# A change to a kernel

A Trainium2 kernel in raw Bass. Each change is traced through the code before it is run; then its result is given, and at the end why.

## The inputs

From the reference program:

~~~python
D_MODEL = 1024
BATCH = 1
SEQ = 1024
DEPTH = 1
CONV_WIDTH = D_MODEL // 2
CONV_K = 3
N_HEADS = 4
HEAD_DIM = D_MODEL // 16
V_DIM = 2 * HEAD_DIM
ATTN_WIDTH = N_HEADS * V_DIM
N_BRANCH = 2
D_FF = 4 * D_MODEL
Q_BLOCK = 128
EPS = 1e-6
IN_WIDTH = 3 * CONV_WIDTH + 3 * ATTN_WIDTH + N_BRANCH * D_MODEL
kernel_name = "hybrid_shortconv_diffattn_alibi_encoder"
_drawn_inputs = setup_inputs
def setup_inputs(seed: int = 0) -> dict:
    key = jax.random.key(seed)
    ks = jax.random.split(key, 12)
    f32 = jnp.float32
    n = lambda k, shp: jax.random.normal(k, shp, dtype=f32)
    return {
        "x": n(ks[0], (BATCH, SEQ, D_MODEL)),
        "w_in": n(ks[1], (DEPTH, D_MODEL, IN_WIDTH)) * D_MODEL ** -0.5,
        "b_gate": 0.01 * n(ks[2], (DEPTH, N_BRANCH, D_MODEL)),
        "conv_w": n(ks[3], (DEPTH, CONV_K, CONV_WIDTH)) * CONV_K ** -0.5,
        "w_conv_out": n(ks[4], (DEPTH, CONV_WIDTH, D_MODEL)) * CONV_WIDTH ** -0.5,
        "lambda_qk": 0.1 * n(ks[5], (DEPTH, 4, HEAD_DIM)),
        "subln_g": 1.0 + 0.02 * n(ks[6], (DEPTH, V_DIM)),
        "w_attn_out": n(ks[7], (DEPTH, ATTN_WIDTH, D_MODEL)) * ATTN_WIDTH ** -0.5,
        "w_o": n(ks[8], (DEPTH, D_MODEL, D_MODEL)) * D_MODEL ** -0.5,
        "norm_g": 1.0 + 0.02 * n(ks[9], (DEPTH, 4, D_MODEL)),
        "w_ff1": n(ks[10], (DEPTH, D_MODEL, D_FF)) * D_MODEL ** -0.5,
        "w_ff2": n(ks[11], (DEPTH, D_FF, D_MODEL)) * D_FF ** -0.5,
    }
def setup_inputs(seed=0):
    import zlib
    import numpy as np
    out = dict(_drawn_inputs(seed))
    spreads = {}
    factors = {'b_gate': 8.0, 'subln_g': 5.575}
    for name, (base, spread) in spreads.items():
        noise = np.random.default_rng([zlib.crc32(name.encode()), seed]).standard_normal(out[name].shape)
        drawn = base * np.exp(spread * noise) if base else spread * noise
        out[name] = __import__('jax').numpy.asarray(drawn.astype(out[name].dtype))
    for name, factor in factors.items():
        out[name] = (out[name] * factor).astype(out[name].dtype)
    return out
~~~

## The kernel

This version passes the check below. Parts that the changes do not touch are left out, as marked.

~~~python
from contextlib import ExitStack
import concourse.bass as bass
from concourse import mybir
ALU = mybir.AluOpType
ACT = mybir.ActivationFunctionType
F32 = mybir.dt.float32
F32R = mybir.dt.float32r
P = 128
D = 1024
S = 1024
KT = D // P
TT = S // P
HALF = 512
NH = S // HALF
CONV_K = 3
CT = D // 2 // P
HEADS = 4
HD = D // 16
QB = S // P
FF = 4 * D
FFC = 4
CHUNKS = FF // P // FFC
EPS = 1e-6
LAM_INIT = 0.8 - 0.6
SCALE = HD ** -0.5
SLOPES = [2.0 ** (-8.0 * (h + 1) / HEADS) for h in range(HEADS)]
RING = 2
PAR_G = 0
PAR_B = PAR_G + 4 * KT
PAR_C = PAR_B + 2 * KT
PAR_S = PAR_C + CONV_K * CT
NPAR = PAR_S + 1
COL_H, COL_B, COL_C = 0, CT * P, 2 * CT * P
COL_Q = 3 * CT * P
COL_K = COL_Q + HEADS * P
COL_V = COL_K + HEADS * P
COL_G = COL_V + HEADS * P
def steps(text):
    return [(word[:-1], int(word[-1])) for word in text.split()]
TURN = steps("C7 q0 O0 q1 T7 TL7 k0 AV1 k1 v0 O1 v1 S0 h0 VT0 X0 M0 C0 h1 S1 X1 T0 M1 TL0 C1 c0 S2 X2 T1 M2 "
             "TL1 C2 c1 S3 X3 b0 T2 M3 TL2 C3 b1 S4 X4 g0 T3 M4 TL3 C4 g1 AV0 S5 X5 T4 M5 TL4 C5 g2 S6 X6 T5 "
             "M6 TL5 C6 g3 S7 X7 T6 M7 TL6")
FROM_LAST_HEAD = steps("C7 O0 T7 TL7 AV1 O1")
FIRST_TURN = [x for x in TURN if x not in FROM_LAST_HEAD]
AFTER = [steps("C7 g0 O0 g1 T7 TL7 ZS0 g2 AV1 ZS1 g3 O1 ZS2"), steps("ZS3 OS0 g0 OS1 g1 OS2 g2 OS3 g3")]
PANELS = ["q", "k", "v", "h", "c", "b", "g"]
GATE_PANELS = 2
HEAD_PANELS = len(PANELS) - 1 + GATE_PANELS
HEAD_UNITS = 2 * HEAD_PANELS
GATE_TURNS = 2 * KT // GATE_PANELS
TB = {x: n for n, x in enumerate([x for x in FIRST_TURN if x[0] in ("VT", "T", "AV", "O")]
                                 + [x for x in FROM_LAST_HEAD if x[0] in ("T", "AV", "O")])}
TB_USES = len(TB)
def laced(units, side):
    return [x for n, unit in enumerate(units) for x in [unit] + side.get(n, [])]
def half_chunk(c, h):
    return [("F1", c, h, j) for j in range(FFC)] + [("F2", c, h, k) for k in range(KT)]
def panel_ends(items):
    return [x for x in items if x[0] in ("W", "F1") or x[0] == "F2" and x[3] % 2 == 1]
def mid_norms(h, first_u, per_unit):
    side = {n: [] for n in range(first_u + KT // per_unit)}
    side[0] = [("MS", h)]
    for n in range(KT // 2 + 1):
        if n > 0:
            side[n + 1] += [("Q", h, 2 * n - 2), ("Q", h, 2 * n - 1)]
        side[n + 1] += [("R", h, 2 * n), ("R", h, 2 * n + 1)] if n < KT // 2 else [("HS", h)]
    for n in range(KT):
        side[first_u + n // per_unit].append(("U", h, n))
    return side
MIDDLE = (laced([("W", n) for n in range(KT)], mid_norms(0, KT - 2, 4))
          + laced(half_chunk(0, 0), mid_norms(1, 2 * KT - 8, 2)) + half_chunk(0, 1))
TILES_HALF = TT // NH
LAST = CHUNKS - 1
def end_norms():
    side = {n: [] for n in range(FFC + KT)}
    for n in range(KT // 2 + 1):
        side[n] += [("YQ", 0, k) for k in (2 * n - 2, 2 * n - 1) if n > 0]
        side[n] += [("YS", 0, k) for k in (2 * n, 2 * n + 1) if n < KT // 2]
    side[4] += [("YN", 0)]
    for k in range(KT):
        side[5 + k // 4].append(("Y", 0, k))
        side[FFC + k] += ([("YQ", 1, k - 1)] if k > 0 else []) + [("YS", 1, k)]
    for t in range(TILES_HALF):
        side[(7, 8, 10, 11)[t]].append(("YT", 0, t))
    return side
END = (half_chunk(LAST, 0) + laced(half_chunk(LAST, 1), end_norms()) + [("YQ", 1, KT - 1), ("YN", 1)]
       + [("Y", 1, k) for k in range(KT)])
FF_BANKS = (0, 1, 6, 7)
RES_BANKS = (2, 3, 5)
SUM_BANK = 4
PASSES = ((0, 0), (0, 1), (1, 0))
def unit_of(i, kind, n, after=False):
    if after:
        return i * (2 * GATE_PANELS) + (2 * HEADS * (len(PANELS) - 1) + n)
    return i * HEAD_UNITS + (2 * PANELS.index(kind) + n)
def panel_of(i, kind, n, after=False, ahead=0):
    per, first = (GATE_PANELS, HEADS * (len(PANELS) - 1)) if after else (HEAD_PANELS, PANELS.index(kind))
    j = first + n // 2 + ahead
    return i * per + j, j % RING, i * (per // RING) + j // RING
def tb_use(i, kind, n):
    return (i - ((kind, n) in FROM_LAST_HEAD)) * TB_USES + TB[kind, n]
def one(ap, i):
    return ap[:, bass.ds(i, 1)].rearrange("p o c -> p (o c)")
def build(nc, x, w_in, b_gate, conv_w, w_conv_out, lambda_qk, subln_g, w_attn_out, w_o, norm_g,
          w_ff1, w_ff2, out):
    ctx = ExitStack()
    def sb(name, shape, dt=F32, scope=None):
        return (scope or ctx).enter_context(nc.sbuf_tensor(name, shape, dt))
    def sem(name):
        return ctx.enter_context(nc.semaphore(name))
    with ctx:
        act_hl = [sb("act_hi", [P, KT, S], F32R), sb("act_lo", [P, KT, S], F32R)]
        w_raw = [sb(f"w_raw{s}", [P, KT, P]) for s in range(RING)]
        w_hl = [[sb(f"w_hi{s}", [P, KT, P], F32R), sb(f"w_lo{s}", [P, KT, P], F32R)] for s in range(RING)]
        ident = sb("ident", [P, P])
        ones = sb("ones", [P, P])
        par = sb("par", [P, NPAR + 2])
        gate_bias = sb("gate_bias", [P, GATE_PANELS])
        stats = sb("stats", [P, 2 * TT])
        small = sb("small", [P, 20])
        staging = [sb(f"staging{s}", [P, HALF]) for s in range(2)]
        dev = sb("dev", [P, HALF])
        neg_lam = par[:, NPAR:NPAR + 1]
        sub_gain = par[:, NPAR + 1:NPAR + 2]
        neg_max, exp_sum, recip = small[:, 0:2], small[:, 2:4], small[:, 4:6]
        weight2, eps, spare, maxima = small[:, 6:7], small[:, 7:8], small[:, 8:9], small[:, 10:12]
        dots, dot_exp, lam_diff = small[:, 12:14], small[:, 14:16], small[:, 16:17]
        with ExitStack() as scope:
            z = sb("z", [P, CT, S], scope=scope)
            o = sb("o", [P, HEADS, S], scope=scope)
            with ExitStack() as loop_scope:
                table = sb("alibi", [P, 2 * S - P], scope=loop_scope)
                inner = sb("inner", [P, S + 2], scope=loop_scope)
                with ExitStack() as s1:
                    xn = sb("xn", [P, TT, D], scope=s1)
                    xsq = [sb(f"xsq{s}", [P, D], scope=s1) for s in range(2)]
# ... lines 137 to 148 left out
                z_hl = [sb("z_hi", [P, CT, S], F32R, s3), sb("z_lo", [P, CT, S], F32R, s3)]
                o_hl = [sb("o_hi", [P, HEADS, S], F32R, s3), sb("o_lo", [P, HEADS, S], F32R, s3)]
                gate_in = [sb(f"gate_in{s}", [P, 2, HALF], scope=s3) for s in range(2)]
                prod = [sb(f"prod{s}", [P, HALF], scope=s3) for s in range(3)]
        m = sb("m", [P, KT, S])
        with ExitStack() as s4:
            x2 = sb("x2", [P, TT, D], scope=s4)
        acc = sb("acc", [P, NH, KT, HALF])
        relu = [sb(f"relu{s}", [P, HALF]) for s in range(2)]
        sq = [sb(f"sq{s}", [P, HALF]) for s in range(2)]
        rstd = sb("rstd", [P, HALF])
        with ExitStack() as s5:
            ssq = [sb(f"ssq{s}", [P, HALF], scope=s5) for s in range(NH)]
        ost0 = sb("ost0", [P, D])
        with ExitStack() as s6:
            f_hl = [sb("f_hi", [P, FFC, S], F32R, s6), sb("f_lo", [P, FFC, S], F32R, s6)]
        ost1 = [sb(f"ost1_{t}", [P, D]) for t in range(TILES_HALF)]
        psum = ctx.enter_context(nc.psum_tensor("psum", [P, 8, HALF], F32))
        SB, TBK = 2, 6
        gates = nc.dram_tensor("gates_scratch", [2, KT, P, S], F32, kind="Internal").ap()
# ... lines 169 to 196 left out
        gate_stored = [sem(f"gate_stored{s}") for s in range(2)]
# ... lines 198 to 212 left out
        o_scaled = sem("o_scaled")
# ... lines 214 to 218 left out
        merge_steps = sem("merge_steps")
        merged_ready = sem("merged_ready")
        wo_done = sem("wo_done")
        m_ready = sem("m_ready")
        msq_ready = sem("m_squares_ready")
        msq_added = sem("m_squares_added")
        x2_landed = sem("x2_landed")
        msum_done = sem("m_sums_done")
        dev_ready = sem("deviations_ready")
        rstd_ready = sem("rstd_ready")
        res_done = sem("residual_transposed")
        m_scaled = sem("m_scaled")
        h_sum_ready = sem("residual_added")
        sq_ready = sem("squares_ready")
        sq_summed = sem("squares_summed")
        u2_scaled = sem("u2_scaled")
        u2_hi = sem("u2_hi")
        u2_ready = sem("u2_ready")
        ff_done = sem("ff_done")
# ... lines 238 to 253 left out
        P_BR = HEADS * (len(PANELS) - 1) + 2 * KT
        P_WO = P_BR + KT
        P_FF = P_WO + NH * KT
        FF_PANELS = FFC + KT // 2
        P_LOOP = P_FF + (NH - 1) * FF_PANELS
        P_END = P_LOOP + (LAST + NH) * FF_PANELS
        GATE_UNITS = 2 * GATE_PANELS
        FF1_UNITS, FF2_UNITS = NH * FFC, NH * KT
        FF_UNITS = FF1_UNITS + FF2_UNITS
        BANKS = len(FF_BANKS)
# ... lines 264 to 266 left out
        half_cols = [slice(h * HALF, (h + 1) * HALF) for h in range(NH)]
        def wait(eng, semaphore, value):
            if not isinstance(value, int) or value > 0:
                eng.wait_ge(semaphore, value)
        def ff_panel(c, h, kind, n):
            return (P_FF if c == 0 else P_LOOP + LAST * FF_PANELS) + h * FF_PANELS + (n if kind == "F1" else FFC + n // 2)
        block = ctx.enter_context(nc.Block())
        @block.sync
        def _(sp):
            def load(panel, slot, *pairs):
                wait(sp, w_split, panel - (RING - 1))
                for dst, src in pairs:
                    sp.dma_start(dst, src).then_inc(w_landed[slot], 32 // len(pairs))
            def w_in_panel(panel, slot, column):
                load(panel, slot, (w_raw[slot][:], w_in_t.rearrange("p k (b c) -> p k b c", c=P)
                                   [:, :, bass.ds(column, 1)].rearrange("p k b c -> p k (b c)")))
            def head_panels(i, js):
                columns = [i + col // P for col in (COL_Q, COL_K, COL_V, COL_H, COL_C, COL_B)]
                columns += [i * GATE_PANELS + (COL_G // P + g) for g in range(GATE_PANELS)]
                for j in js:
                    w_in_panel(i * HEAD_PANELS + j, j % RING, columns[j])
# ... lines 288 to 297 left out
            def branch_load(i, j, panel):
                cols = bass.ds(i * (RING * P) + j * P, P)
                load(panel, j, (w_raw[j][:, 0:CT], w_co_t[:, :, cols]), (w_raw[j][:, CT:KT], w_ao_t[:, :, cols]))
            def w_o_load(i, j, panel):
                load(panel, j, (w_raw[j][:], w_o_t[:, :, bass.ds(i * (RING * P) + j * P, P)]))
            def branch_turn(i, next_load):
                for j in range(RING):
                    next_load(j)
                    for h in range(NH):
                        if isinstance(i, int):
                            sp.wait_ge(gate_stored[h], 16 * (KT + i * RING + j + 1))
                        sp.wait_ge(br_read, i * (4 * RING) + 4 * j + 2 * h + 2)
                        sp.dma_start(gate_in[h][:], gates[:, bass.ds(i * RING + j, 1), :, half_cols[h]]
                                     .rearrange("b o p c -> p (b o) c")).then_inc(gate_landed[h], 16)
# ... lines 312 to 330 left out
            def ff_panels(c, first):
                for j in range(FFC):
                    load(first + j, j % RING, (w_raw[j % RING][:], w1_t[:, :, bass.ds(c * (FFC * P) + j * P, P)]))
                for j in range(KT // 2):
                    slot = (FFC + j) % RING
                    load(first + (FFC + j), slot,
                         (w_raw[slot][:].rearrange("p (k d) c -> p k (d c)", d=2),
                          w2_t[:, bass.ds(c * FFC, FFC), j * 2 * P:(j + 1) * 2 * P]))
# ... lines 339 to 368 left out
            def add_squares(number, slot, h):
                pool.wait_ge(msq_ready, number + 1)
                pool.wait_ge(msq_added, number + 2)
                nc.gpsimd.tensor_tensor(ssq[h][:], ssq[h][:], relu[slot][:], ALU.add).then_inc(msq_added, 1)
# ... lines 373 to 387 left out
        def _(pe):
            pe.sem_inc(m_ready, 2)
            def product(bank, stat, moving, kts, last=None):
                terms = [(kt, a, b) for kt in kts for a, b in PASSES]
                for t, (kt, a, b) in enumerate(terms):
                    if last and t == len(terms) - len(PASSES):
                        pe.wait_ge(*last)
                    mm = nc.tensor.matmul(bank, stat(a, kt), moving(b, kt), start=(t == 0),
                                          stop=(t == len(terms) - 1))
                return mm
# ... lines 398 to 400 left out
            def turn_x(h):
                pe.wait_ge(xn_ready, (h + 1) * (TT // NH))
                for kt in range(KT):
                    n = h * KT + kt
                    wait(pe, u_ready, n - 3)
                    for t in range(4):
                        mm = nc.tensor.transpose(psum[:, SB + n % 4, t * P:(t + 1) * P],
                                                 xn[:, 4 * h + t, kt * P:(kt + 1) * P], ident[:])
                    mm.then_inc(xt_done, 1)
            def walk(i, steps, after=False):
                for kind, n in steps:
# ... lines 412 to 447 left out
                    elif kind in ("VT", "T"):
# ... lines 449 to 454 left out
                        for k in range(TT):
                            mm = nc.tensor.transpose(psum[:, TBK + k // 4, (k % 4) * P:(k % 4 + 1) * P],
                                                     src[:, k * P:(k + 1) * P], ident[:])
                        mm.then_inc(tb_done, 1)
                    elif kind == "AV":
                        pe.wait_ge(tb_free, tb_use(i, kind, n))
                        product(psum[:, TBK], lambda a, kt: v_hl[a][:, kt], lambda b, kt: at_hl[b][:, kt],
                                range(TT)).then_inc(tb_done, 1)
                    elif kind == "O":
                        pe.wait_ge(osq_ready, i * 2 + (n - 1))
                        pe.wait_ge(tb_free, tb_use(i, kind, n))
                        nc.tensor.matmul(psum[:, TBK], ones[:], dev[:], start=True, stop=True).then_inc(tb_done, 1)
            turn_x(0)
            pe.wait_ge(u_ready, KT)
# ... lines 469 to 475 left out
            walk(HEADS + 1, AFTER[1], True)
            pe.wait_ge(s_read, HEADS * QB)
            pe.wait_ge(tb_free, HEADS * TB_USES)
            pe.sem_inc(br_read, 4)
            with pe.Fori(HEADS + len(AFTER), GATE_TURNS) as i:
                walk(i, [("g", n) for n in range(GATE_UNITS)], True)
            pe.wait_ge(gate_ready, GATE_TURNS * GATE_UNITS)
            pe.wait_ge(zlo_ready, CT)
            pe.wait_ge(olo_ready, HEADS)
            with pe.Fori(0, KT // RING) as i:
                for j in range(RING):
                    pe.wait_ge(w_split, i * RING + (P_BR + j + 1))
                    for h in range(NH):
                        for br in range(2):
                            pe.wait_ge(br_read, i * (4 * RING) + (4 * j + 2 * h + br + 1))
                            src = (z_hl, o_hl)[br]
                            product(psum[:, 2 * h + br], lambda a, kt: w_hl[j][a][:, CT * br + kt],
                                    lambda b, kt: src[b][:, kt, half_cols[h]], range(CT)).then_inc(br_done, 1)
            pe.wait_ge(br_read, 4 * KT + 2)
            pe.wait_ge(merged_ready, NH * KT - 1)
            def w_o_unit(slot, panel, number, h):
                pe.wait_ge(w_split, panel + 1)
                pe.wait_ge(m_ready, number + 1)
                product(psum[:, slot], lambda a, kt: w_hl[slot][a][:, kt],
                        lambda b, kt: act_hl[b][:, kt, half_cols[h]], range(KT)).then_inc(wo_done, 1)
            with pe.Fori(0, KT // RING) as i:
                for j in range(RING):
                    w_o_unit(j, i * RING + (P_WO + j), i * RING + j, 0)
            def ff1_unit(bank, slot, h):
                product(psum[:, bank], lambda a, kt: w_hl[slot][a][:, kt],
                        lambda b, kt: act_hl[b][:, kt, half_cols[h]], range(KT)).then_inc(ff_done, 1)
            def ff2_unit(bank, slot, dd, h, last=None):
                product(psum[:, bank], lambda a, kt: w_hl[slot][a][:, 2 * kt + dd],
                        lambda b, kt: f_hl[b][:, kt, half_cols[h]], range(FFC), last).then_inc(ff_done, 1)
            def square_sum(n):
                pe.wait_ge(sq_ready, n + 1)
                nc.tensor.matmul(psum[:, SUM_BANK], ones[:], sq[n % 2][:], start=(n % KT == 0),
                                 stop=(n % KT == KT - 1)).then_inc(sq_summed, 1)
            def walk2(items):
                for kind, *where in items:
                    if kind == "W":
                        n, = where
                        if n == 0:
                            pe.wait_ge(merged_ready, NH * KT)
                        w_o_unit(n % RING, P_WO + KT + n, KT + n, 1)
                    elif kind == "MS":
                        h, = where
                        pe.wait_ge(msq_added, NH + KT * (h + 1))
                        wait(pe, dev_ready, 2 * h)
                        nc.tensor.matmul(psum[:, SUM_BANK], ones[:], ssq[h][:], start=True, stop=True
                                         ).then_inc(msum_done, 1)
                    elif kind == "R":
                        h, kt = where
                        n = h * KT + kt
                        if n == 0:
                            pe.wait_ge(x2_landed, 16 * TT)
                        wait(pe, h_sum_ready, n - 2)
                        for t in range(4):
                            mm = nc.tensor.transpose(psum[:, RES_BANKS[n % 3], t * P:(t + 1) * P],
                                                     x2[:, 4 * h + t, kt * P:(kt + 1) * P], ident[:])
                        mm.then_inc(res_done, 1)
                    elif kind == "Q":
                        h, kt = where
                        if kt == 0:
                            pe.wait_ge(dev_ready, 2 * h + 1)
                        square_sum(h * KT + kt)
                    elif kind == "F1":
                        c, h, j = where
                        panel = ff_panel(c, h, "F1", j)
                        pe.wait_ge(w_split, panel + 1)
                        if c + h == 0:
                            if j < NH:
                                pe.wait_ge(m_ready, 2 + NH * KT - 1 + j)
                        else:
                            pe.wait_ge(acc_done, c * FF2_UNITS + h * KT - BANKS + j + 1)
                        if c == 0 and j == 0:
                            pe.wait_ge(u2_ready, (h + 1) * KT)
                        ff1_unit(FF_BANKS[j % BANKS], panel % RING, h)
                    elif kind == "F2":
# ... lines 555 to 561 left out
                            last = (f_ready, c * FF1_UNITS + (h + 1) * FFC)
                        if k < BANKS:
                            pe.wait_ge(relu_done, c * FF1_UNITS + h * FFC + k + 1)
                        else:
                            pe.wait_ge(acc_done, c * FF2_UNITS + h * KT + k - BANKS + 1)
                        ff2_unit(FF_BANKS[k % BANKS], panel % RING, k % 2, h, last)
                    elif kind == "YQ":
                        h, kt = where
                        if kt == 0:
                            pe.wait_ge(dev_ready, 2 * NH + h)
                        square_sum((NH + h) * KT + kt)
                    elif kind == "YT":
                        _, t = where
                        pe.wait_ge(y_ready, KT)
                        wait(pe, ost0_ready, 2 * t)
                        for kt in range(KT):
                            mm = nc.tensor.transpose(psum[:, 2 + kt // 4, (kt % 4) * P:(kt % 4 + 1) * P],
                                                     m[:, kt, t * P:(t + 1) * P], ident[:])
                        mm.then_inc(yt_done[0], 1)
                    elif kind == "Y" and where[0] == 1:
                        _, kt = where
                        if kt == 0:
                            pe.wait_ge(acc_done, CHUNKS * FF2_UNITS)
                            pe.wait_ge(ost0_ready, 2 * TILES_HALF)
                            pe.wait_ge(dev_ready, 3 * NH)
                        pe.wait_ge(y_ready, KT + kt + 1)
                        for t in range(TILES_HALF):
                            mm = nc.tensor.transpose(psum[:, 2 * t + kt // 4, (kt % 4) * P:(kt % 4 + 1) * P],
                                                     m[:, kt, HALF + t * P:HALF + (t + 1) * P], ident[:])
                        mm.then_inc(yt_done[1], 1)
            walk2(MIDDLE)
            with pe.Fori(1, LAST) as i:
                for j in range(FFC):
                    pe.wait_ge(w_split, i * FF_PANELS + (P_LOOP + j + 1))
# ... lines 596 to 616 left out
        def _(act):
            for src, a, b in ((norm_g, PAR_G, PAR_B), (b_gate, PAR_B, PAR_C), (conv_w, PAR_C, PAR_S)):
                act.dma_start(par_rows[a:b, :], src.rearrange("l n (k c) -> (l n k) c", c=P)).then_inc(par_landed, 16)
            act.dma_start(par_rows[PAR_S:NPAR, :], subln_g).then_inc(par_landed, 16)
            act.dma_start(lqk[:].rearrange("p n c -> p (n c)"),
                          lambda_qk.rearrange("l n c -> l (n c)").to_broadcast([P, 4 * HD])).then_inc(par_landed, 16)
            def split_hi(panel, slot, turns):
                act.wait_ge(w_landed[slot], turns * 32 + 32)
                nc.scalar.activation(w_hl[slot][0][:], w_raw[slot][:], ACT.Copy).then_inc(w_hi, 1)
            def squares(n, src):
                wait(act, sq_summed, n - 1)
                nc.scalar.activation(sq[n % 2][:], src, ACT.Square).then_inc(sq_ready, 1)
            act.wait_ge(dots_ready, 2)
            nc.scalar.activation(dot_exp, dots, ACT.Exp).then_inc(dot_exp_ready, 1)
            act.wait_ge(vec_setup, 1)
            for h in range(NH):
                for t in range(4 * h, 4 * h + 4, 2):
                    act.wait_ge(x_landed[t], 16)
                    wait(act, row_sums[0], t // 2)
                    nc.scalar.activation(xsq[0][:], xn[:, t], ACT.Square, accum_out=stats[:, t:t + 1]
                                         ).then_inc(row_sums[0], 1)
                for s in range(2):
                    act.wait_ge(row_sums[s], 2 * h + 2)
                nc.scalar.activation(stats[:, TT + 4 * h:TT + 4 * h + 4], stats[:, 4 * h:4 * h + 4], ACT.Sqrt,
                                     bias=eps, scale=1.0 / D).then_inc(row_dev, 1)
                if h == 0:
                    split_hi(0, 0, 0)
                    act.wait_ge(par_ready, 1)
                for kt in range(KT):
                    n = h * KT + kt
                    act.wait_ge(xt_done, n + 1)
                    nc.scalar.activation(act_hl[0][:, kt, half_cols[h]], psum[:, SB + n % 4], ACT.Copy,
                                         scale=par[:, PAR_G + kt:PAR_G + kt + 1]).then_inc(u_hi, 1)
            split_hi(1, 1, 0)
            nc.scalar.preload_act_table(ACT.Exp)
            def walk(i, steps, after=False):
                for kind, n in steps:
                    if kind in PANELS:
# ... lines 655 to 657 left out
                        if kind == "q":
                            for c in range(2):
                                ins = nc.scalar.activation(q_st[c][own[c], half_cols[h]], psum[own[c], h], ACT.Copy)
                            ins.then_inc(qk_hi, 1)
                        elif kind == "k":
                            for c in range(2):
                                for rows in (own[c], other[c]):
                                    ins = nc.scalar.activation(k_st[c][rows, half_cols[h]], psum[own[c], h], ACT.Copy)
                            ins.then_inc(qk_hi, 1)
                        elif kind == "v":
                            wait(act, a_ready, i * QB)
                            nc.scalar.activation(vt[:, half_cols[h]], psum[:, h], ACT.Copy).then_inc(vt_ready, 1)
                        elif kind == "h":
                            nc.scalar.activation(inner[:, 1 + h * HALF:1 + (h + 1) * HALF], psum[:, h], ACT.Copy
                                                 ).then_inc(h_ready, 1)
                        elif kind == "g":
                            if n == 0:
                                act.wait_ge(bias_ready, i + 1)
                            wait(act, gate_stored[h], i * (16 * GATE_PANELS) + 16 * (n // 2))
                            nc.scalar.activation(staging[h][:], psum[:, h], ACT.Tanh, scale=0.5,
                                                 bias=gate_bias[:, n // 2:n // 2 + 1]).then_inc(gate_ready, 1)
                            act.wait_ge(gate_ready, i * GATE_UNITS + (n + 1))
                            act.dma_start(one(gates.rearrange("b k p s -> p (b k) s"), i * GATE_PANELS + n // 2)
# ... lines 681 to 688 left out
                    elif kind in ("VT", "T"):
                        act.wait_ge(tb_done, tb_use(i, kind, n) + 1)
                        dst = v_hl[0][:] if kind == "VT" else at_hl[0][:, :, (n % 4) * P:(n % 4 + 1) * P]
                        nc.scalar.activation(dst, tb_tiles, ACT.Copy).then_inc(tb_hi, 1)
                    elif kind == "AV":
                        wait(act, o_scaled, i * 2 - n)
                        act.wait_ge(tb_done, tb_use(i, kind, n) + 1)
                        nc.scalar.activation(dev[:], psum[:, TBK], ACT.Square).then_inc(osq_ready, 1)
                    elif kind == "O":
                        act.wait_ge(tb_done, tb_use(i, kind, n) + 1)
                        nc.scalar.activation(dev[:], psum[:, TBK], ACT.Sqrt, bias=eps, scale=1.0 / (2 * HD)
                                             ).then_inc(tb_free, 1)
                    elif kind == "ZS":
                        act.wait_ge(z_ready, NH * HEADS)
                        act.wait_ge(s_read, QB * HEADS)
                        nc.scalar.activation(z_hl[0][:, n], z[:, n], ACT.Copy).then_inc(zhi_ready, 1)
                    elif kind == "OS":
                        act.wait_ge(tb_free, HEADS * TB_USES)
                        act.wait_ge(o_scaled, 2 * n + 2)
                        nc.scalar.activation(o_hl[0][:, n], o[:, n], ACT.Copy).then_inc(ohi_ready, 1)
            walk(0, FIRST_TURN)
            with act.Fori(1, HEADS) as i:
# ... lines 711 to 721 left out
            def w_o_square(slot, number):
                act.wait_ge(wo_done, number + 1)
                act.wait_ge(msq_added, number + 1)
                nc.scalar.activation(relu[slot][:], psum[:, slot], ACT.Square).then_inc(msq_ready, 1)
            def split_next(panel):
                if panel + RING < P_END:
                    split_hi(panel + RING, panel % RING, panel // RING + 1)
            with act.Fori(0, KT // RING) as i:
                for j in range(RING):
                    w_o_square(j, i * RING + j)
                    split_hi(i * RING + (P_WO + j + RING), j, i + (P_WO + j + RING) // RING)
            def relu_squared_unit(bank, unit, hidden, slot, next_split=None):
                act.wait_ge(ff_done, unit + 1)
                wait(act, f_ready, hidden - 1)
                nc.scalar.activation(relu[slot][:], psum[:, bank], ACT.Relu).then_inc(relu_done, 1)
                act.wait_ge(relu_done, hidden + 1)
                nc.scalar.activation(relu[slot][:], relu[slot][:], ACT.Square).then_inc(relu_squared, 1)
                if next_split:
                    next_split()
            def deviation(n):
                wait(act, rstd_ready, n)
                nc.scalar.activation(dev[:], psum[:, SUM_BANK], ACT.Sqrt, bias=eps, scale=1.0 / D
                                     ).then_inc(dev_ready, 1)
            def walk2(items):
                for kind, *where in items:
                    if kind == "W":
                        n, = where
                        w_o_square(n % RING, KT + n)
                        split_next(P_WO + KT + n)
                    elif kind == "MS":
                        h, = where
                        act.wait_ge(msum_done, h + 1)
                        deviation(2 * h)
                    elif kind == "R":
                        h, kt = where
                        act.wait_ge(h_sum_ready, h * KT + kt + 1)
                        squares(h * KT + kt, m[:, kt, half_cols[h]])
                    elif kind == "HS":
                        h, = where
                        act.wait_ge(sq_summed, (h + 1) * KT)
                        deviation(2 * h + 1)
                    elif kind == "U":
                        h, kt = where
                        act.wait_ge(u2_scaled, h * KT + kt + 1)
                        nc.scalar.activation(act_hl[0][:, kt, half_cols[h]], staging[kt % 2][:], ACT.Copy
                                             ).then_inc(u2_hi, 1)
                    elif kind == "F1":
                        c, h, j = where
                        if c + h + j == 0:
                            act.wait_ge(msq_added, NH + NH * KT)
                        relu_squared_unit(FF_BANKS[j % BANKS], c * FF_UNITS + h * (FFC + KT) + j,
                                          c * FF1_UNITS + h * FFC + j, j % 2,
                                          lambda: split_next(ff_panel(c, h, "F1", j)))
                    elif kind == "F2":
                        c, h, k = where
                        if k % 2 == 1:
                            act.wait_ge(ff_done, c * FF_UNITS + h * (FFC + KT) + FFC + k + 1)
                            split_next(ff_panel(c, h, "F2", k))
                    elif kind == "YS":
                        h, kt = where
                        act.wait_ge(acc_done, LAST * FF2_UNITS + h * KT + kt + 1)
                        squares((NH + h) * KT + kt, acc[:, h, kt])
                    elif kind == "YN":
                        h, = where
                        act.wait_ge(sq_summed, (NH + h + 1) * KT)
                        deviation(2 * NH + h)
                    elif kind == "YT":
                        _, t = where
                        act.wait_ge(yt_done[0], t + 1)
                        wait(act, stored0, 16 * t)
                        nc.scalar.activation(ost0[:, 0:HALF], psum[:, 2], ACT.Copy).then_inc(ost0_ready, 1)
            walk2(MIDDLE)
            with act.Fori(1, LAST) as i:
# ... lines 795 to 813 left out
        def _(dve):
            vec = nc.vector
            def lo_part(dst_hl, idx, src, semaphore, gain=None):
                hi, lo = dst_hl[0][idx].bitcast(F32), dst_hl[1][idx]
                if gain is None:
                    return vec.tensor_tensor(lo, src, hi, ALU.subtract).then_inc(semaphore, 1)
                return vec.scalar_tensor_tensor(out=lo, in0=src, scalar=gain, in1=hi, op0=ALU.mult,
                                                op1=ALU.subtract).then_inc(semaphore, 1)
            def split_lo(panel, slot):
                dve.wait_ge(w_hi, panel + 1)
                vec.tensor_tensor(w_hl[slot][1][:], w_raw[slot][:], w_hl[slot][0][:].bitcast(F32), ALU.subtract
                                  ).then_inc(w_split, 1)
# ... lines 826 to 867 left out
            def walk(i, steps, after=False):
                for kind, n in steps:
# ... lines 870 to 952 left out
                    elif kind == "O":
# ... lines 954 to 958 left out
                        vec.scalar_tensor_tensor(out=span, in0=span, scalar=sub_gain, in1=dev[:], op0=ALU.mult,
                                                 op1=ALU.mult).then_inc(o_scaled, 1)
                    elif kind == "ZS":
                        dve.wait_ge(zhi_ready, n + 1)
# ... lines 963 to 973 left out
            with dve.Fori(0, KT // RING) as i:
                for j in range(RING):
                    for h in range(NH):
# ... lines 977 to 990 left out
                        dve.wait_ge(merge_steps, i * (4 * RING) + (2 * n + 1))
                        vec.tensor_scalar(hi, prod[2][:], 0.5, None, ALU.mult).then_inc(merge_steps, 1)
                        dve.wait_ge(merge_steps, i * (4 * RING) + (2 * n + 2))
                        vec.scalar_tensor_tensor(out=lo, in0=prod[2][:], scalar=0.5, in1=hi.bitcast(F32),
                                                 op0=ALU.mult, op1=ALU.subtract).then_inc(merged_ready, 1)
            def w_o_copy(slot, number, kt, h):
                dve.wait_ge(msq_ready, number + 1)
                vec.tensor_scalar(one(m, kt)[:, half_cols[h]], psum[:, slot], 1.0, None, ALU.mult
                                  ).then_inc(m_ready, 1)
            def split_next(panel):
                if panel + RING < P_END:
                    split_lo(panel + RING, panel % RING)
            with dve.Fori(0, KT // RING) as i:
                for j in range(RING):
                    w_o_copy(j, i * RING + j, i * RING + j, 0)
                    split_lo(i * RING + (P_WO + j + RING), j)
            def inverse(n):
                dve.wait_ge(dev_ready, n + 1)
                vec.reciprocal(rstd[:], dev[:]).then_inc(rstd_ready, 1)
                dve.wait_ge(rstd_ready, n + 1)
            def scale_by(out_ap, in_ap, norm, kt, semaphore):
                col = PAR_G + norm * KT + kt
                vec.scalar_tensor_tensor(out=out_ap, in0=in_ap, scalar=par[:, col:col + 1], in1=rstd[:],
                                         op0=ALU.mult, op1=ALU.mult).then_inc(semaphore, 1)
            def split_f(slot, hidden, j, h):
                dve.wait_ge(relu_squared, hidden + 1)
                vec.tensor_copy(f_hl[0][:, j, half_cols[h]], relu[slot][:]).then_inc(fhi_ready, 1)
                dve.wait_ge(fhi_ready, hidden + 1)
                lo_part(f_hl, (slice(None), j, half_cols[h]), relu[slot][:], f_ready)
            def walk2(items):
                for kind, *where in items:
                    if kind == "W":
                        n, = where
                        w_o_copy(n % RING, KT + n, n, 1)
                    elif kind == "MS":
                        h, = where
                        inverse(2 * h)
                    elif kind == "R":
                        h, kt = where
                        n = h * KT + kt
                        span = m[:, kt, half_cols[h]]
                        if kt == 0:
                            dve.wait_ge(m_ready, 2 + (h + 1) * KT)
                        scale_by(span, span, 1, kt, m_scaled)
                        dve.wait_ge(m_scaled, n + 1)
                        dve.wait_ge(res_done, n + 1)
                        vec.tensor_tensor(span, psum[:, RES_BANKS[n % 3]], span, ALU.add).then_inc(h_sum_ready, 1)
                    elif kind == "HS":
                        h, = where
                        inverse(2 * h + 1)
                        dve.wait_ge(h_sum_ready, (h + 1) * KT)
                    elif kind == "U":
                        h, kt = where
                        n = h * KT + kt
                        if n == 0:
                            for s in range(2):
                                dve.wait_ge(gate_stored[s], 16 * 2 * KT)
                        wait(dve, u2_ready, n - 1)
                        scale_by(staging[n % 2][:], m[:, kt, half_cols[h]], 2, kt, u2_scaled)
                        for k in ([kt - 1] if kt > 0 else []) + ([kt] if kt == KT - 1 else []):
                            dve.wait_ge(u2_hi, h * KT + k + 1)
                            lo_part(act_hl, (slice(None), k, half_cols[h]), staging[k % 2][:], u2_ready)
                    elif kind == "F1":
                        c, h, j = where
                        split_f(j % 2, c * FF1_UNITS + h * FFC + j, j, h)
                        if c > 0:
# ... lines 1057 to 1068 left out
                    elif kind == "YN":
                        h, = where
                        inverse(2 * NH + h)
                        dve.wait_ge(acc_done, LAST * FF2_UNITS + (h + 1) * KT)
                    elif kind == "Y":
                        h, kt = where
# ... lines 1075 to 1078 left out
                    elif kind == "YT":
                        _, t = where
                        dve.wait_ge(yt_done[0], t + 1)
                        wait(dve, stored0, 16 * t)
                        vec.tensor_copy(ost0[:, HALF:D], psum[:, 3]).then_inc(ost0_ready, 1)
            walk2(MIDDLE)
            dve.wait_ge(w_split, FF_PANELS + P_LOOP + RING)
# ... lines 1086 to 1108 left out
NAMES = ["x", "w_in", "b_gate", "conv_w", "w_conv_out", "lambda_qk", "subln_g", "w_attn_out", "w_o", "norm_g",
         "w_ff1", "w_ff2"]
def kernel(**inputs):
# ... lines 1112 to 1116 left out
    for name in NAMES:
        a = np.ascontiguousarray(inputs[name])
        arrays[f"in_{name}"] = a
        args.append(nc.dram_tensor(f"in_{name}", a.shape, mybir.dt.from_np(a.dtype), kind="ExternalInput").ap())
    args.append(nc.dram_tensor("out_0", (1, S, D), F32, kind="ExternalOutput").ap())
# ... lines 1122 to 1125 left out
~~~

## The check

Each version is built for the chip and then run in the instruction-level simulator with its race detector on. The run must end, and the outputs must be finite and agree with the reference within bounds. A version can fail by a data race, a semaphore race, a deadlock, NaN or inf, wrong values, a read of memory that it has not written, or a refusal by the build. The simulator fills memory that was never written with NaN and refuses most reads of bytes that still belong to an earlier tile. The race detector takes semaphore waits and drains, with what follows from them, as order. Queue order serves between TensorE's matmuls and transposes, except in the row-tile case below; on another engine it does not order a compute instruction's write after an earlier compute instruction's read, whatever the distance. It also counts as data races, when nothing orders them, two engines on one PSUM bank and 32-partition quadrant, reads included; two matmuls from different row tiles of one tiling mode into one bank and quadrant; and two Pool instructions in which different Q7 cores both read or both write the same 16 partitions, the cores being counted from each operand's start partition. A wait on an engine's compute instruction covers its earlier compute instructions. Most reads of SBUF or PSUM bytes last written under another tensor's name are refused, padding included.

## Change 1, to the kernel above

~~~diff
--- before.py
+++ after.py
@@ -57,33 +57,39 @@
     return [("F1", c, h, j) for j in range(FFC)] + [("F2", c, h, k) for k in range(KT)]
 def panel_ends(items):
     return [x for x in items if x[0] in ("W", "F1") or x[0] == "F2" and x[3] % 2 == 1]
-def mid_norms(h, first_u, per_unit):
-    side = {n: [] for n in range(first_u + KT // per_unit)}
+def mid_norms(h, u_side):
+    side = {n: [] for n in range(5 + len(u_side))}
     side[0] = [("MS", h)]
-    for n in range(KT // 2 + 1):
-        if n > 0:
-            side[n + 1] += [("Q", h, 2 * n - 2), ("Q", h, 2 * n - 1)]
-        side[n + 1] += [("R", h, 2 * n), ("R", h, 2 * n + 1)] if n < KT // 2 else [("HS", h)]
-    for n in range(KT):
-        side[first_u + n // per_unit].append(("U", h, n))
+    side[1] = [("B", 2 * h)]
+    for k in range(KT):
+        side[1 + k // 3].append(("R", h, k))
+    for k in range(KT):
+        side[2 + k // 3].insert(k % 3, ("Q", h, k))
+    side[4].append(("HS", h))
+    side[5] = [("B", 2 * h + 1)]
+    k = 0
+    for n, tiles in enumerate(u_side):
+        side.setdefault(5 + n, []).extend(("U", h, j) for j in range(k, k + tiles))
+        k += tiles
     return side
-MIDDLE = (laced([("W", n) for n in range(KT)], mid_norms(0, KT - 2, 4))
-          + laced(half_chunk(0, 0), mid_norms(1, 2 * KT - 8, 2)) + half_chunk(0, 1))
+MIDDLE = (laced([("W", n) for n in range(KT)], mid_norms(0, (3, 3, 2)))
+          + laced(half_chunk(0, 0), mid_norms(1, (2, 2, 2, 2))) + half_chunk(0, 1))
 TILES_HALF = TT // NH
 LAST = CHUNKS - 1
 def end_norms():
     side = {n: [] for n in range(FFC + KT)}
-    for n in range(KT // 2 + 1):
-        side[n] += [("YQ", 0, k) for k in (2 * n - 2, 2 * n - 1) if n > 0]
-        side[n] += [("YS", 0, k) for k in (2 * n, 2 * n + 1) if n < KT // 2]
-    side[4] += [("YN", 0)]
+    for n in range(3):
+        side[n] += [("YQ", 0, k) for k in range(4 * n - 4, 4 * n) if k >= 0]
+        side[n] += [("YS", 0, k) for k in range(4 * n, 4 * n + 4) if k < KT]
+    side[2] += [("YN", 0)]
+    side[3] += [("B", 2 * NH)]
     for k in range(KT):
-        side[5 + k // 4].append(("Y", 0, k))
+        side[3 + k // 4].append(("Y", 0, k))
         side[FFC + k] += ([("YQ", 1, k - 1)] if k > 0 else []) + [("YS", 1, k)]
     for t in range(TILES_HALF):
-        side[(7, 8, 10, 11)[t]].append(("YT", 0, t))
+        side[(5, 7, 8, 10)[t]].append(("YT", 0, t))
     return side
-END = (half_chunk(LAST, 0) + laced(half_chunk(LAST, 1), end_norms()) + [("YQ", 1, KT - 1), ("YN", 1)]
+END = (half_chunk(LAST, 0) + laced(half_chunk(LAST, 1), end_norms()) + [("YQ", 1, KT - 1), ("YN", 1), ("B", 2 * NH + 1)]
        + [("Y", 1, k) for k in range(KT)])
 FF_BANKS = (0, 1, 6, 7)
 RES_BANKS = (2, 3, 5)
@@ -117,13 +123,14 @@
         par = sb("par", [P, NPAR + 2])
         gate_bias = sb("gate_bias", [P, GATE_PANELS])
         stats = sb("stats", [P, 2 * TT])
-        small = sb("small", [P, 20])
+        small = sb("small", [P, 28])
         staging = [sb(f"staging{s}", [P, HALF]) for s in range(2)]
         dev = sb("dev", [P, HALF])
         neg_lam = par[:, NPAR:NPAR + 1]
         sub_gain = par[:, NPAR + 1:NPAR + 2]
         neg_max, exp_sum, recip = small[:, 0:2], small[:, 2:4], small[:, 4:6]
         weight2, eps, spare, maxima = small[:, 6:7], small[:, 7:8], small[:, 8:9], small[:, 10:12]
+        tok_dev, tok_inv = small[:, 20:24], small[:, 24:28]
         dots, dot_exp, lam_diff = small[:, 12:14], small[:, 14:16], small[:, 16:17]
         with ExitStack() as scope:
             z = sb("z", [P, CT, S], scope=scope)
@@ -155,7 +162,7 @@
             x2 = sb("x2", [P, TT, D], scope=s4)
         acc = sb("acc", [P, NH, KT, HALF])
         relu = [sb(f"relu{s}", [P, HALF]) for s in range(2)]
-        sq = [sb(f"sq{s}", [P, HALF]) for s in range(2)]
+        sq = [sb(f"sq{s}", [P, HALF]) for s in range(2)] + staging
         rstd = sb("rstd", [P, HALF])
         with ExitStack() as s5:
             ssq = [sb(f"ssq{s}", [P, HALF], scope=s5) for s in range(NH)]
@@ -225,6 +232,9 @@
         x2_landed = sem("x2_landed")
         msum_done = sem("m_sums_done")
         dev_ready = sem("deviations_ready")
+        inv_ready = sem("inverses_ready")
+        diag_ready = sem("inverses_on_diagonals")
+        spread_done = sem("inverses_spread")
         rstd_ready = sem("rstd_ready")
         res_done = sem("residual_transposed")
         m_scaled = sem("m_scaled")
@@ -507,10 +517,15 @@
             def ff2_unit(bank, slot, dd, h, last=None):
                 product(psum[:, bank], lambda a, kt: w_hl[slot][a][:, 2 * kt + dd],
                         lambda b, kt: f_hl[b][:, kt, half_cols[h]], range(FFC), last).then_inc(ff_done, 1)
+            def token_sums(src, first, last):
+                for t in range(TILES_HALF):
+                    mm = nc.tensor.matmul(psum[:, SUM_BANK, t:t + 1], src[:, t * P:(t + 1) * P], ones[:, 0:1],
+                                          start=(first and t == 0), stop=(last and t == TILES_HALF - 1),
+                                          skip_group_check=True)
+                return mm
             def square_sum(n):
                 pe.wait_ge(sq_ready, n + 1)
-                nc.tensor.matmul(psum[:, SUM_BANK], ones[:], sq[n % 2][:], start=(n % KT == 0),
-                                 stop=(n % KT == KT - 1)).then_inc(sq_summed, 1)
+                token_sums(sq[n % 4], n % KT == 0, n % KT == KT - 1).then_inc(sq_summed, 1)
             def walk2(items):
                 for kind, *where in items:
                     if kind == "W":
@@ -521,9 +536,13 @@
                     elif kind == "MS":
                         h, = where
                         pe.wait_ge(msq_added, NH + KT * (h + 1))
-                        wait(pe, dev_ready, 2 * h)
-                        nc.tensor.matmul(psum[:, SUM_BANK], ones[:], ssq[h][:], start=True, stop=True
-                                         ).then_inc(msum_done, 1)
+                        wait(pe, rstd_ready, 2 * h)
+                        token_sums(ssq[h], True, True).then_inc(msum_done, 1)
+                    elif kind == "B":
+                        n, = where
+                        pe.wait_ge(diag_ready, n + 1)
+                        nc.tensor.matmul(psum[:, SUM_BANK], ones[:], dev[:], start=True, stop=True
+                                         ).then_inc(spread_done, 1)
                     elif kind == "R":
                         h, kt = where
                         n = h * KT + kt
@@ -537,7 +556,7 @@
                     elif kind == "Q":
                         h, kt = where
                         if kt == 0:
-                            pe.wait_ge(dev_ready, 2 * h + 1)
+                            pe.wait_ge(rstd_ready, 2 * h + 1)
                         square_sum(h * KT + kt)
                     elif kind == "F1":
                         c, h, j = where
@@ -568,7 +587,7 @@
                     elif kind == "YQ":
                         h, kt = where
                         if kt == 0:
-                            pe.wait_ge(dev_ready, 2 * NH + h)
+                            pe.wait_ge(rstd_ready, 2 * NH + h)
                         square_sum((NH + h) * KT + kt)
                     elif kind == "YT":
                         _, t = where
@@ -583,7 +602,7 @@
                         if kt == 0:
                             pe.wait_ge(acc_done, CHUNKS * FF2_UNITS)
                             pe.wait_ge(ost0_ready, 2 * TILES_HALF)
-                            pe.wait_ge(dev_ready, 3 * NH)
+                            pe.wait_ge(rstd_ready, 3 * NH)
                         pe.wait_ge(y_ready, KT + kt + 1)
                         for t in range(TILES_HALF):
                             mm = nc.tensor.transpose(psum[:, 2 * t + kt // 4, (kt % 4) * P:(kt % 4 + 1) * P],
@@ -624,8 +643,13 @@
                 act.wait_ge(w_landed[slot], turns * 32 + 32)
                 nc.scalar.activation(w_hl[slot][0][:], w_raw[slot][:], ACT.Copy).then_inc(w_hi, 1)
             def squares(n, src):
-                wait(act, sq_summed, n - 1)
-                nc.scalar.activation(sq[n % 2][:], src, ACT.Square).then_inc(sq_ready, 1)
+                if n == 0:
+                    for s in range(2):
+                        act.wait_ge(gate_stored[s], 16 * 2 * KT)
+                if n % KT == 0:
+                    wait(act, u2_ready, n)
+                wait(act, sq_summed, n - 3)
+                nc.scalar.activation(sq[n % 4][:], src, ACT.Square).then_inc(sq_ready, 1)
             act.wait_ge(dots_ready, 2)
             nc.scalar.activation(dot_exp, dots, ACT.Exp).then_inc(dot_exp_ready, 1)
             act.wait_ge(vec_setup, 1)
@@ -739,8 +763,8 @@
                 if next_split:
                     next_split()
             def deviation(n):
-                wait(act, rstd_ready, n)
-                nc.scalar.activation(dev[:], psum[:, SUM_BANK], ACT.Sqrt, bias=eps, scale=1.0 / D
+                wait(act, inv_ready, n)
+                nc.scalar.activation(tok_dev, psum[:, SUM_BANK, 0:TILES_HALF], ACT.Sqrt, bias=eps, scale=1.0 / D
                                      ).then_inc(dev_ready, 1)
             def walk2(items):
                 for kind, *where in items:
@@ -752,6 +776,10 @@
                         h, = where
                         act.wait_ge(msum_done, h + 1)
                         deviation(2 * h)
+                    elif kind == "B":
+                        n, = where
+                        act.wait_ge(spread_done, n + 1)
+                        nc.scalar.activation(rstd[:], psum[:, SUM_BANK], ACT.Copy).then_inc(rstd_ready, 1)
                     elif kind == "R":
                         h, kt = where
                         act.wait_ge(h_sum_ready, h * KT + kt + 1)
@@ -1006,8 +1034,15 @@
                     split_lo(i * RING + (P_WO + j + RING), j)
             def inverse(n):
                 dve.wait_ge(dev_ready, n + 1)
-                vec.reciprocal(rstd[:], dev[:]).then_inc(rstd_ready, 1)
-                dve.wait_ge(rstd_ready, n + 1)
+                vec.reciprocal(tok_inv, tok_dev).then_inc(inv_ready, 1)
+                dve.wait_ge(inv_ready, n + 1)
+                if n == 0:
+                    dve.wait_ge(o_scaled, HEADS * NH)
+                else:
+                    dve.wait_ge(spread_done, n)
+                for t in range(TILES_HALF):
+                    ins = vec.tensor_scalar(dev[:, t * P:(t + 1) * P], ident[:], tok_inv[:, t:t + 1], None, ALU.mult)
+                ins.then_inc(diag_ready, 1)
             def scale_by(out_ap, in_ap, norm, kt, semaphore):
                 col = PAR_G + norm * KT + kt
                 vec.scalar_tensor_tensor(out=out_ap, in0=in_ap, scalar=par[:, col:col + 1], in1=rstd[:],
@@ -1025,6 +1060,9 @@
                     elif kind == "MS":
                         h, = where
                         inverse(2 * h)
+                    elif kind == "B":
+                        n, = where
+                        dve.wait_ge(rstd_ready, n + 1)
                     elif kind == "R":
                         h, kt = where
                         n = h * KT + kt
@@ -1042,9 +1080,8 @@
                     elif kind == "U":
                         h, kt = where
                         n = h * KT + kt
-                        if n == 0:
-                            for s in range(2):
-                                dve.wait_ge(gate_stored[s], 16 * 2 * KT)
+                        if kt == 0:
+                            dve.wait_ge(sq_summed, n + KT)
                         wait(dve, u2_ready, n - 1)
                         scale_by(staging[n % 2][:], m[:, kt, half_cols[h]], 2, kt, u2_scaled)
                         for k in ([kt - 1] if kt > 0 else []) + ([kt] if kt == KT - 1 else []):
~~~

### Trace

1. The hunks in order:
   - `mid_norms(h, u_side)` and `MIDDLE`: new placement of MS, B, R, Q, HS, U.
   - `end_norms` and `END`: YQ/YS in fours, YN at 2, B, Y from 3, YT at 5, 7, 8, 10, plus a last B.
   - `small` goes 20 to 28 columns; `tok_dev` 20:24, `tok_inv` 24:28. `sq` becomes four buffers, the last two being `staging`.
   - Semaphores `inv_ready`, `diag_ready`, `spread_done` are added.
   - PE: `token_sums`, B, and MS/Q/YQ/Y waits moved from `dev_ready` to `rstd_ready`.
   - ACT: `squares` gains waits and `n % 4`; `deviation` writes `tok_dev`; B copies bank 4 to `rstd`.
   - DVE: `inverse` writes `tok_inv` and diagonals in `dev`; B waits; U waits on `sq_summed`.

2. Schedule of the first half. Keys are 0..7 for `(3, 3, 2)`. Side 1 is B0, R0, R1, R2. Side 2 holds R3..R5, and inserts at 0, 1, 2 give Q0, Q1, Q2, R3, R4, R5. Side 3 is Q3, Q4, Q5, R6, R7; side 4 is Q6, Q7, HS; side 5 is B1, U0..U2; side 6 U3..U5; side 7 U6, U7. The second half has keys 0..8 against 12 units. Every item is placed once.

3. Are the sums right? `token_sums` uses a [P,128] slice as stationary and `ones[:, 0:1]` as moving, so the output is [128 tokens, 1] in column t of bank 4. Only t=0 of the first call has `start`. The Trainium skill's PSUM page says `first_mm` clears the bits of the whole bank, so columns 1..3 overwrite and later calls add. The B matmul sets all 512 columns' bits, and the next sum's first `start` clears them. Values are correct.

4. Does the spread give the old `rstd`? `dev[p, tP+j]` is `ident[p,j] * tok_inv[p,t]`; the product with `ones` puts inverse (j,t) in every row. Each operand is a [P,1] scalar or an fp32 SBUF slice, legal on VectorE. `tok_dev` is written by the Sqrt before `reciprocal` reads it, through `dev_ready`.

5. Bank 4 across engines. MS0 sums, `msum_done` 1, ACT Sqrt, `dev_ready` 1, DVE, `diag_ready` 1, PE B0, `spread_done` 1, ACT Copy, `rstd_ready` 1, and Q0 waits on `rstd_ready` 1. MS1 waits for 2, Q(1,0) for 3, YQ(0,0) for 4, YQ(1,0) for 5, Y(1,0) for 6. No matmul meets an ACT read; the chain closes the bank.

6. Can `tok_inv` be overwritten while the diagonal operations still read it? Inverse 1 waits for `dev_ready` 2, which follows `sq_summed` 8, hence `rstd_ready` 1, `spread_done` 1 and `diag_ready` 1, the last diagonal's increment. Ordered by semaphores, without queue order. `dev` itself: inverse 0 waits for `o_scaled` 8, covering all earlier head uses; inverse n waits for `spread_done` n.

7. `rstd` has a new writer, ACT. B1's copy follows `diag_ready` 2, issued on DVE after the R(0,*) reads; B2 follows inverse 2, after U(0,*). B4 follows the U(1,*) reads and B5 the Y(0,*) reads. DVE's B waits give the reads their data.

8. Staging as squares buffers. Squares 2 writes `staging[0]`; squares 0 has already waited for both `gate_stored` at 256, equal to 16 stores of 16. Slot reuse: squares 4 needs `sq_summed` 1, and Q0 stands in side 2 before R3. Squares 7 needs 4, and Q3 precedes R6. U(0,0) waits for `sq_summed` 8, U(1,0) for 16, so the scaling does not overwrite a square still being summed.

9. Space. At the end scope: `act_hl` 65536, `w_raw` 8192, `w_hl` 16384, `ident` and `ones` 1024, `par` 252, `gate_bias` 8, `stats` 64, `small` 112, `staging` 4096, `dev` 2048: 97716. Adding `m` 32768, `acc` 32768, `relu` 4096, `sq` 4096, `rstd` 2048, `ost0` 4096, `f_hl` 32768 gives 210356, under the limit of about 208 KiB. The s3 scope reaches the same sum. The attention scope has left-out lines; its growth is 32 bytes.

10. The new ACT wait is `if n % KT == 0: wait(act, u2_ready, n)`. Which values does it take? R gives n = h*8+kt, YS gives `(NH + h) * KT + kt`.
    - n = 0: no wait.
    - n = 8 (R(1,0)): `u2_ready` 8. DVE's U(0,7) does the `lo_part` for k = 7 after `u2_hi` 8, and ACT issues that copy in W7's side list, earlier than R(1,0). Satisfied.
    - n = 16 (YS(0,0)): `u2_ready` 16, reached after U(1,7).
    - n = 24 (YS(1,0)): `u2_ready` 24.

11. Can `u2_ready` reach 24? Its printed increments are the `lo_part(act_hl, ...)` calls under DVE's U. Per half, kt = 0 gives none, kt = 1..6 one each, kt = 7 two: eight. U appears only in `mid_norms`, called for h = 0 and h = 1, so the count ends at 16. Neither `end_norms` nor `half_chunk` creates U. PE's largest printed wait on it is `(h + 1) * KT` = 16. DVE and ACT parts of the end are left out, but no printed line or schedule item adds to this count there.

12. Is n = 24 really issued? `side[FFC + k]` gets `("YS", 1, k)`, so YS(1,0) is in side 4 of `half_chunk(LAST, 1)`. ACT runs `squares(24, acc[:, 1, 0])` and waits for 24 with the semaphore at 16. `sq_ready` stays at 24; PE's YQ(1,0), in side 5, waits for 25 and stops. ACT's later items, `yt_done` copies and the weight splits behind F2, stop too, so `w_hi` and the outputs never complete.

13. The remaining end placement: YS(0,4) needs `sq_summed` 17, with YQ(0,0) before it in side 1; YN(0) in side 2 follows YQ(0,7). Those progress. Nothing on the way there shows a race or a wrong value.

14. Weighing: the sums, spread, bank 4 and buffer reuse close through semaphores. The wait at n = 24 asks for eight increments that have no source, on every schedule. The forecast is that ACT stops for ever in the final half chunk and the run deadlocks.

Verdict before the run: it deadlocks (chance of passing: 4 in 100).

### Result

The version deadlocked.

~~~text
DeadlockException: Deadlock detected!
simulate(): machine quiescent with 39 timeline(s) still parked — deadlock:
  core 0 I-4294: parked on SemWait { wait: SyncWait { sync_type: semaphore, id: 177, ant_name: Some("squares_ready"), wait_mode: sem_ge_imm, wait_value: Some(25), wait_reg: None }, receive_overhead_ns: 29 }
  core 0 I-512: parked on SemWait { wait: SyncWait { sync_type: semaphore, id: 194, ant_name: Some("ost1_by_activation"), wait_mode: sem_ge_imm, wait_value: Some(1), wait_reg: None }, receive_overhead_ns: 0 }
  core 0 I-5605: parked on SemWait { wait: SyncWait { sync_type: semaphore, id: 181, ant_name: Some("u2_ready"), wait_mode: sem_ge_imm, wait_value: Some(24), wait_reg: None }, receive_overhead_ns: 4 }
  core 0 I-636: parked on SemWait { wait: SyncWait { sync_type: semaphore, id: 192, ant_name: Some("ost0_ready"), wait_mode: sem_ge_imm, wait_value: Some(2), wait_reg: None }, receive_overhead_ns: 8 }
  core 0 I-7213: parked on SemWait { wait
~~~

## Trying a fix

Steps 10 to 12: the message's `u2_ready` wait for 24 is ACT's at n = 24, and the `squares_ready` wait for 25 is PE's YQ(1,0) behind it. A repair must cap the count at the U total, `NH * KT` = 16, keeping staging protected.

~~~diff
--- before.py
+++ after.py
@@ -648,5 +648,5 @@
                         act.wait_ge(gate_stored[s], 16 * 2 * KT)
                 if n % KT == 0:
-                    wait(act, u2_ready, n)
+                    wait(act, u2_ready, min(n, NH * KT))
                 wait(act, sq_summed, n - 3)
                 nc.scalar.activation(sq[n % 4][:], src, ACT.Square).then_inc(sq_ready, 1)
~~~

The waits become 8, 16 and 16, all reachable; 16 covers every U read of `staging`, and `sq_summed` still guards slot reuse. No count or space changes. The run had already passed YS(0,7), so YQ(1,*), YN(1), B5 and Y(1,*) are newly exercised: `rstd_ready` reaches 6 before bank 4 is reused. The left-out end code and races reported only later are the remaining risk; passing is likely. Chance of passing: 87 in 100.

The patched version passed the check.

The patched version passed, so the stop at n = 24 is gone and the check found no second fault behind it. It was not run on a chip. The patch cures the fault: 16 counts all U work on `staging`, and the targets 8 and 16 stand as before. The try's word "must" is too strong: at n = 24 the wait could also be left out, because ACT has already waited for 16 at n = 16. It gives up no part of the change, and no other printed wait needs mending. The end code that the try called a remaining risk passed this check too.

## Why change 1 failed

A wait above a semaphore's final count never ends; the rule comes from the code's arithmetic and the message. Before the change, `squares` wrote only its own two `sq` buffers under `sq_summed`, so it needed no wait on `u2_ready`; sharing `staging` brought the need to write it only after the U reads. A chip would hang too, since the Trainium skill's page on debugging hangs lists an unsatisfiable semaphore wait as a cause. That is not run.

The trace in hindsight. The forecast was right. Steps 10 to 12 decided it, and they hold. The message prints the waits; the final counts come from the code. Step 11 leaned on left-out DVE and ACT lines of the end for having no further increment; the parked wait for 24 bears that out. The pass of the patched version settles for the checker the doubts of steps 3 to 9 on bank 4, `rstd`, buffer reuse and space, the left-out attention scope in step 9 included.

To carry over. When a wait's target is computed from an index, evaluate the target for every caller up to the last index and compare it with the count that the semaphore reaches by increments that do not themselves depend on that wait. Here the end phase goes on numbering squares after the U steps that feed `u2_ready` have ended.
